# A change to a kernel

A Trainium2 kernel in raw Bass. Each change is traced through the code before it is run; then its result is given, and at the end why.

## The inputs

From the reference program:

~~~python
D_MODEL = 1024
BATCH = 1
SEQ = 256
DEPTH = 1
HEAD_DIM = 64
N_HEADS_DIL = 8
N_HEADS_MOBA = 8
N_HEADS_SELF = N_HEADS_DIL + N_HEADS_MOBA
DIL_WIDTH = N_HEADS_DIL * HEAD_DIM
MOBA_WIDTH = N_HEADS_MOBA * HEAD_DIM
MIX_WIDTH = DIL_WIDTH + MOBA_WIDTH
DILATION_PAIRS = ((128, 1), (512, 4), (2048, 16))
MOBA_BLOCK = 256
MOBA_TOPK = 3
MOBA_QCHUNK = 16
N_BUCKETS = 32
MAX_DISTANCE = 2048
N_MEM = 256
N_HEADS_MEM = 4
HEAD_DIM_MEM = D_MODEL // N_HEADS_MEM
D_FF = 2816
CONV_WIDTH = 3
EPS = 1e-6
NEG_INF = -1e30
DEPTH_2 = 2
GRID_W = 64
CTX_LEN = 256
N_Q_HEADS = 8
N_KV_HEADS = 2
GQA_GROUP = N_Q_HEADS // N_KV_HEADS
HEAD_DIM_2 = 128
ATTN_WIDTH = N_Q_HEADS * HEAD_DIM_2
KV_WIDTH = N_KV_HEADS * HEAD_DIM_2
ROPE_THETA = 10000.0
ROPE_FREQS = HEAD_DIM_2 // 4
Q_BLOCK = 128
ATTN_SCALE = 1.0 / math.sqrt(HEAD_DIM_2)
GMLP_WIDTH = D_MODEL
GMLP_GROUPS = 4
GMLP_GROUP_DIM = GMLP_WIDTH // GMLP_GROUPS
CHUNK = 128
CONV_WIDTH_2 = D_MODEL
CONV_KERNEL = 31
N_BRANCHES = 3
def setup_inputs(seed=0):
    out = dict(first_inputs(seed))
    for name, value in second_inputs(seed + 1).items():
        if name != "x":
            out[name + "_2"] = value
    return out
def setup_inputs(seed=0):
    import zlib
    import numpy as np
    out = dict(_drawn_inputs(seed))
    spreads = {}
    factors = {'g_out_dil': 4.975,
     'g_out_moba': 4.935,
     'g_cross': 8.0,
     'g_mem': 8.0,
     'g_ffn': 4.575,
     'conv_b': 6.783,
     'ctx_2': 2.95,
     'q_norm_g_2': 8.0,
     'k_norm_g_2': 8.0,
     'conv_b_2': 7.782,
     'conv_norm_b_2': 8.0}
    for name, (base, spread) in spreads.items():
        noise = np.random.default_rng([zlib.crc32(name.encode()), seed]).standard_normal(out[name].shape)
        drawn = base * np.exp(spread * noise) if base else spread * noise
        out[name] = __import__('jax').numpy.asarray(drawn.astype(out[name].dtype))
    for name, factor in factors.items():
        out[name] = (out[name] * factor).astype(out[name].dtype)
    return out
~~~

## The kernel

This version passes the check below. Parts that the changes do not touch are left out, as marked.

~~~python
import math
from contextlib import ExitStack
import numpy as np
import concourse.bass as bass
from concourse import mybir
F32 = mybir.dt.float32
F32R = mybir.dt.float32r
I32 = mybir.dt.int32
ALU = mybir.AluOpType
ACT = mybir.ActivationFunctionType
AX = mybir.AxisListType
P = 128
S = 256
D = 1024
KT = D // P
NQ = 4
NW = 512
EPS = 1e-6
# ... lines 19 to 23 left out
NT1 = FF1 // P
HEADS_MEM, HD_MEM = 4, 256
GRID_W, ROPE_THETA = 64, 10000.0
HD2, QH, KVH = 128, 8, 2
Q_OFF, K_OFF = 0, 1024
# ... lines 29 to 31 left out
LAYERS = 2
class Step:
    def __init__(self, kind, after=None, **args):
        self.kind, self.after = kind, after or {}
        self.of = args.get("of")
        self.l, self.s, self.h, self.g = args.get("l"), args.get("s"), args.get("h"), args.get("g")
        self.c, self.j, self.half = args.get("c"), args.get("j"), args.get("half")
        self.res, self.xn, self.src, self.dst = args.get("res"), args.get("xn"), args.get("src"), args.get("dst")
        self.slot, self.own, self.out = args.get("slot"), args.get("own"), args.get("out")
        self.scale, self.shift, self.imm, self.banks = (args.get(k) for k in ("scale", "shift", "imm", "banks"))
        self.ready, self.wait, self.tab, self.tk = (args.get(k) for k in ("ready", "wait", "tab", "tk"))
        self.rq, self.rk, self.gv, self.gu = (args.get(k) for k in ("rq", "rk", "gv", "gu"))
        self.job, self.taps, self.rb_free = (args.get(k) for k in ("job", "taps", "rb_free"))
        self.tap, self.last = args.get("tap"), args.get("last")
        self.po = args.get("po")
        self.gate, self.first = args.get("gate"), args.get("first")
        self.evac, self.w, self.n0, self.typ = (args.get(k) for k in ("evac", "w", "n0", "typ"))
        self.k0, self.nk, self.cols, self.units, self.aux = (args.get(k) for k in ("k0", "nk", "cols", "units", "aux"))
# ... lines 50 to 63 left out
def rope_constants():
    freqs = HD2 // 4
    row = np.repeat(np.arange(S // GRID_W), GRID_W).astype(np.float32)
    col = np.tile(np.arange(GRID_W), S // GRID_W).astype(np.float32)
# ... lines 68 to 71 left out
def make_plan():
    jobs = []
    def job(evac, w, n0, typ, slot, k0=0, nk=KT, n=NW, ready=None, **args):
        units = [[0, 1], [2, 3], [4, 5], [6, 7]] if nk == 8 else [[0, 1], [2, 3], [4], [5]]
        jb = Step("job", evac=evac, w=w, n0=n0, typ=typ, slot=slot, k0=k0, nk=nk, cols=n, units=units,
                             ready=ready or {}, aux=[[], [], [], []], **args)
        jobs.append(jb)
        return jb
    def put(jb, q, kind, **args):
        p = Step(kind, **args)
        jb.aux[q].append(p)
        return p
# ... lines 84 to 87 left out
    def transposed(jb, q, src, slot, ready, scale=None, shift=None, imm=1.0, banks=(0, 1, 2, 3)):
        return put(jb, q, "T", src=src, slot=slot, scale=scale, shift=shift, imm=imm, banks=banks,
                   after={"pe": ready})
    ada = [dict(l=l, c=c) for l in range(LAYERS) for c in range(6 * D // NW)]
    n_ada = [0]
    def ada_job():
        a = ada[n_ada[0]]
        n_ada[0] += 1
        return job("ada", f"ada{a['l']}", a["c"] * NW, "C", None, l=a["l"], c=a["c"], ready={0: [("pp_c4", None, 0, 1)]})
    a0 = ada_job()
    put(a0, 0, "pp_c")
    st_x = put(a0, 1, "pn_stat", res="x", xn="RB", after={"act": [("x_in", None, 0, 16)], "dve": [("x_in", None, 0, 16)]})
    a1 = ada_job()
# ... lines 101 to 111 stand in the diff
    j_qb = job("cp", "w_in", 1536, "W", 0, ready=u, dst=("RA", 0))
    j_qb.after = {"act": [("t_pe", t_m, 4, 4)]}
    j_kb = job("cp", "w_in", 2048, "W", 0, ready=u, dst=("RA", 1))
    j_vb = job("cp", "w_in", 2560, "A", 0, ready=u, dst=("Yc", 1))
    a3 = ada_job()
    um = quarters(t_m)
    j_km0 = job("cp", "w_kv", 0, "W", 1, ready=um, dst=("TT", 0))
    j_km1 = job("cp", "w_kv", 512, "W", 1, ready=um, dst=("TT", 1))
    a4 = ada_job()
# ... lines 121 to 127 stand in the diff
    for g in range(8):
        h = hosts[g]
        last = put(h, 0, "ba", g=g, ready=srcs[g // 4])
# ... lines 131 to 147 stand in the diff
    mas = []
    for h in range(HEADS_MEM):
        m = put(mh[h], 0, "ma", h=h, slot=1, ready=[("cp_done", j_q1, 1, 1)])
        put(mh[h], 3, "maT", of=m)
        put(mh[h + 1], 1, "maV", of=m)
        mas.append(m)
# ... lines 154 to 161 stand in the diff
        gj = job("cgate", "w_gate", c * NW, "W", 0, n=n, ready=quarters(t_f), c=c)
        uj = job("up", "w_up", c * NW, "W", 0, n=n, c=c, out=slot)
        uj.gate = gj
# ... lines 165 to 184 stand in the diff
        st = put(jb, q, "pn_stat", res=s, xn=xn, after={"act": wait, "dve": wait}, po=po)
        return transposed(jt, qt, xn, slot, [("pn_xn", st, 1, 1)], scale=("gs", l, s, which), shift=("sh", l, s, which))
    CONV_NAMES = ["kv", "q0", "q1", "ga1", "gg1", "gv0", "gv1", "gu0", "gu1", "gate0", "gate1", "branch0", "branch1", "gate2",
                  "gate3", "branch2"]
    CONV_AT = {"x": [2, 1, 0, 2, 0, 3, 3, 0, 3, 4, 4, 5, 6, 6, 6, 6], "c": [2, 2, 0, 2, 0, 2, 2, 0, 2, 3, 4, 6, 7, 6, 7, 6]}
    CONV_PE_AT = [(name, q) for name in ("gate2", "gate3", "branch2") for q in range(3)]
    def mixer(l, s, t_h, slots, tab=None, kvc=None):
# ... lines 192 to 194 left out
        J = {}
# ... lines 196 to 201 left out
        q0 = add("q0", "q", w, Q_OFF, "A", h_, c=0)
# ... lines 203 to 216 left out
        ba, bg, co = pair(0, "attn", a_), pair(1, "gmlp", b_), pair(2, "conv", b_)
        wo = [job("ycp", f"out{l}", j * NW, "A", a_, j=j) for j in range(2)]
# ... lines 219 to 222 left out
        else:
            tab = put(gg0, 0, "tab", l=l, s=s)
# ... lines 225 to 229 left out
        kv.after = {"act": [("gl_o", gg0, 1, 1)]}
        rk = put(q0, 0, "rk", of=kv, s=s, tab=tab)
        q0.after = {"act": [("rk_done", rk, 1, 1)]}
        tk = put(q1, 2, "tk", of=rk, own=own)
        rq0 = put(q1, 0, "rq", of=q0, s=s, tab=tab)
        q1.after = {"act": [("rq_done", rq0, 1, 1)]}
        tq0 = put(ga1, 0, "tq", of=rq0, banks=(0, 1))
        rq1 = put(gg1, 0, "rq", of=q1, s=s, tab=tab)
        ga1.after = {"act": [("tk_pe", tk, 1, 1)]}
        gg1.after = {"act": [("rq_done", rq1, 1, 1)]}
        hosts = [ga1, gg1, gv[0], gv[1], gu[0], gu[1], gates[0], gates[1], ba[0]]
# ... lines 241 to 267 left out
        sp = put(ba[0], 3, "spatial", l=l, of=gvn, gu=gu)
# ... lines 269 to 287 left out
        put(gates[4], 3, "ln_var", of=lm)
        lo = [put(gates[5], 1 + 2 * h, "ln_out", of=lm, l=l, slot=b_, half=h) for h in range(2)]
        co[0].ready = co[1].ready = {0: [("ln_lo", lo[0], 1, 1)], 2: [("ln_lo", lo[1], 1, 1)]}
        t1 = transposed(co[1], 2, "RA", a_, [("br_out", co[0], 1, 1)], imm=0.5, banks=(0, 1))
# ... lines 292 to 302 stand in the diff
        def up2(c):
            f1.append(f10 if f10 and c == 0 else job("relu2", f"ff1{l}", c * NW, "W", i_, c=c, out=(o1, o2)[(c // 2) % 2], ready=quarters(t)))
        def dn(k):
            rr = {0: [("r2_lo", f1[2 * k], 1, 1)], 2: [("r2_lo", f1[2 * k + 1], 1, 1)]}
            for n in range(2):
                f2.append(job("acc0" if k == 0 else "accy" if k == 3 else "acc", f"ff2{l}", n * NW, "A", (o1, o2)[k % 2], k0=k * KT, ready=rr, j=n))
                f2[-1].first_of, f2[-1].before = f2[n], f2[max(0, len(f2) - 3)]
        if f10:
            f10.ready = quarters(t)
        for step in (0, 1, 2, 3), "d0", (4, 5), "d1", (6, 7), "d2", "d3":
            if step[0] == "d":
                dn(int(step[1]))
            else:
                for c in step:
                    up2(c)
# ... lines 318 to 338 stand in the diff
    t_c1 = prenorm(f2[4], 0, f2[5], 0, 1, "c", 0, "RA", 0, po=po_c)
# ... lines 340 to 349 stand in the diff
    frees = dict(cp="cp_done", q="q_cp", kv="kv_cp", res="res_done", gelu="ge_out", glu_a="gl_a", glu_g="gl_th",
                 gate="ga_th", branch="br_out", relu2="r2_relu", acc0="ac_cp", acc="ac_add", accy="y_cp", ycp="y_cp",
                 cgate="cg_cp", up="up_mul", ada="ad_cp")
    bank = {}
# ... lines 354 to 356 left out
    def use(p, banks, after):
        p.bank_free = {b: bank[b] for b in banks if b in bank}
        for b in banks:
            bank[b] = after
    gb_reader, gb_count, conv_ops = None, 0, 0
    for jb in jobs + [None]:
        for p in ([x for q in jb.aux for x in q] if jb else tail):
# ... lines 364 to 380 left out
            elif k == "ba":
                use(p, (0, 1), ("ba_sb", p, 2, 2))
            elif k == "baT":
                use(p, (2, 3), ("ba_pt", p.of, 2, 2))
# ... lines 385 to 391 stand in the diff
                use(p, (1,), ("ma_pt", p.of, 1, 1))
            elif k == "maV":
                use(p, (2,), ("ma_lo", p.of, 1, 1))
            elif k == "modT":
# ... lines 396 to 440 left out
    for i, jb in enumerate(jobs):
        jb.i = i
        jb.two_back = jobs[i - 2] if i >= 2 else None
# ... lines 444 to 459 left out
def build(nc, A, out):
    jobs, tail = make_plan()
    with ExitStack() as ctx:
        def sb(name, shape, dt=F32):
            return ctx.enter_context(nc.sbuf_tensor(name, shape, dt))
        sem = {n: ctx.enter_context(nc.semaphore(n)) for n in SEMS}
# ... lines 466 to 472 left out
        ohi = sb("ohi", [P, 3, KT, S], F32R)
        olo = sb("olo", [P, 3, KT, S], F32R)
        chi = sb("chi", [P, KT, P], F32R)
        res = {"x": sb("xres", [P, 2 * D]), "c": sb("cres", [P, 2 * D])}
        RA, RB = sb("RA", [P, 2 * D]), sb("RB", [P, 2 * D])
        qT = sb("qT", [P, 8 * S])
        kvb = sb("kvb", [P, 4, 2 * S])
        Pb, PTb = sb("Pb", [P, 2, 2 * S]), sb("PTb", [P, 4 * S])
        AB = sb("AB", [P, 4 * S])
        GLP = sb("GLP", [P, KT, S + 2 * PAD2])
        Yc = sb("Yc", [P, 8 * S])
        TT = sb("TT", [P, 2, 4 * S])
        GB = sb("GB", [P, D])
        ident, ones = sb("ident", [P, P]), sb("ones", [P, P])
        C1, C2, CW = sb("C1", [P, P]), sb("C2", [P, 88]), sb("CW", [P, LAYERS, TAPS2 * KT])
# ... lines 488 to 492 left out
        MF = sb("MF", [48, 4, P])
        modc = sb("modc", [P, 4, 48])
        gsc = sb("gsc", [P, 4, 16])
        st = sb("st", [P, 16, 16])
# ... lines 497 to 499 left out
        aps = ctx.enter_context(nc.psum_tensor("aps", [P, 4, NW], F32))
        mod_dram = nc.dram_tensor("mod_dram", [LAYERS, 4, 6 * D], F32)
        grow_dram = nc.dram_tensor("grow_dram", [LAYERS, 2, 2, D], F32)
        toep_dram = nc.dram_tensor("toep_dram", [HEADS1, 384], F32)
        flat = {"RA": RA, "RB": RB, "qT": qT, "Yc": Yc, "xres": res["x"], "cres": res["c"]}
        def rows(t):
            return t[:, :].rearrange("p (m d) -> p m d", m=2)
        def bank(b):
            return aps[:, b, :]
        PR = Yc[:, 0:7 * P].rearrange("p (i c) -> p i c", i=7)
# ... lines 510 to 515 left out
        def column(spec, kt):
# ... lines 517 to 520 left out
            _, l, s, which = spec
# ... lines 522 to 525 left out
        def wait(eng, *events):
            for e in events:
                eng.wait_ge(sem[e[0]], value(e))
# ... lines 529 to 538 left out
        def tiles(ap, a):
            return ap.rearrange("p (a b) -> p a b", a=a)
        def t_step(p, b):
            if len(p.banks) == 4:
                return 1
            return 1 if b in (0, 3) else 3
# ... lines 545 to 551 stand in the diff
                    sp.dma_start(part(raw, jb, q), weight(jb, q)).then_inc(loaded[q], 16)
            wait(sp, ev("po_x", tail[0], 2, 2))
            sp.dma_start(out[0].rearrange("(m p) d -> p m d", p=P), rows(res["x"])).then_inc(sem["out_st"], 16)
            sp.wait_ge(sem["out_st"], 16)
        @block.gpsimd
        def _(pool):
            def load(dst, src, name):
                pool.dma_start(dst, src).then_inc(sem[name], 16)
            pool.memset(ident[:], 0.0).then_inc(sem["ident_ready"], 1)
# ... lines 561 to 586 stand in the diff
            load(MSK, A["mask"], "rb_in")
            load(cos2[:], A["cos2"].rearrange("(m p) d -> p m d", p=P), "cst_in")
            load(sinpm[:], A["sinpm"].rearrange("(m p) d -> p m d", p=P), "cst_in")
            def toep(p):
                pool.wait_ge(sem["tp_r"], 1)
                pool.dma_start(toep_dram.ap(), TR).then_inc(sem["tp_st"], 16)
                pool.wait_ge(sem["tp_st"], 16)
                for g in range(2):
                    bias_load(g)
            def bias_load(g):
                src = bass.AP(tensor=toep_dram, offset=g * 4 * 384, ap=[[1, P], [384, 4], [1, S]])
# ... lines 598 to 616 left out
            def mod_t(p):
# ... lines 618 to 620 left out
                for k in range(2):
                    pool.dma_start(grow_dram.ap()[p.l, v, k].rearrange("(r c) -> r c", c=P),
                                   MF[16 + 24 * k:24 + 24 * k, 3, :]).then_inc(sem["mf_st"], 16)
                pool.wait_ge(sem["mf_st"], 32 * (p.n + 1))
            def gb(p):
                if p.free:
                    wait(pool, p.free)
                if p.src[0] == "g_final":
                    src = A["g_final"]
                elif p.src[0] == "gmlp_g":
                    src = A["gmlp_norm_g"][p.src[1]]
                else:
                    _, l, s, k = p.src
                    src = grow_dram.ap()[l, 1 if s == "c" else 0, k]
                load(GB[:], src.partition_broadcast(P), "gb_in")
            def tab(p):
# ... lines 637 to 657 left out
        def _(pe):
            mm = nc.tensor.matmul
            def free(p):
                for e in p.bank_free.values():
                    wait(pe, e)
            def pp_c(p):
                pe.wait_ge(sem["ident_ready"], 2)
                pe.wait_ge(sem["c_in"], 32)
                nc.tensor.transpose(aps[:, 3, 0:16], PR[0:16, 6, :], ident[0:16, 0:16]).then_inc(sem["pp_pc"], 1)
            def pp(p):
                free(p)
                pe.wait_ge(sem["pr_in"], 16 * 24)
# ... lines 670 to 675 left out
            def toep(p):
                free(p)
                pe.wait_ge(sem["rb_in"], 48)
                mm(aps[0:HEADS1, 3, 0:384], tabT[:], OH, start=True, stop=True).then_inc(sem["tp_pe"], 1)
            def T(p):
                wait(pe, *p.after["pe"])
                src = rows(flat[p.src])
                for b in p.banks:
                    if b in p.bank_free:
                        wait(pe, p.bank_free[b])
# ... lines 686 to 690 left out
            def ba(p):
                free(p)
                wait(pe, *p.ready)
# ... lines 694 to 707 left out
            def baV(p):
                free(p)
                v = tiles(Yc[:, (p.of.g // 4) * 4 * S:(p.of.g // 4 + 1) * 4 * S], 2)
                for hh in range(2):
                    wait(pe, ev("ba_pt", p.of, 2, hh + 1))
                    h = 2 * (p.of.g % 4) + hh
                    o = aps[HD1 * hh:HD1 * hh + HD1, 0, 0:S]
                    mm(o, v[:, 0, h * HD1:(h + 1) * HD1], PTb[:, hh * 2 * S:hh * 2 * S + S], start=True, stop=False)
                    t = mm(o[:, P:S], v[:, 1, h * HD1:(h + 1) * HD1], PTb[:, hh * 2 * S + S:hh * 2 * S + S + P],
                           start=False, stop=True)
# ... lines 718 to 730 stand in the diff
                for m in range(2):
                    for i in range(2):
                        k = 2 * p.h + i
                        t = mm(aps[:, 0, m * S:(m + 1) * S], qT[:, k * S + m * P:k * S + m * P + P],
# ... lines 735 to 753 left out
            def mod_t(p):
                free(p)
                wait(pe, ev("mf_sum", p.of))
                nc.tensor.transpose(aps[:, 3, 0:48], MF[:, 0, :], ident[0:48, 0:48]).then_inc(sem["mf_pe"], 1)
# ... lines 758 to 776 left out
            def at(p):
                wait(pe, ev("tk_cp", p.tk), ev("tq_cp", p.rq))
                kv = p.h // (QH // KVH)
                for m in range(2):
                    wait(pe, p.bank_free[m])
# ... lines 782 to 845 left out
            def unit(jb, q):
                pe.wait_ge(lo_done[q], jb.i + 1)
                wait(pe, *jb.ready.get(q, []))
                if q == 0 and jb.two_back:
                    wait(pe, jb.two_back.free)
# ... lines 851 to 879 left out
        def _(act):
            A_ = nc.scalar.activation
            steps = [0]
            def link(ins):
                steps[0] += 1
                ins.then_inc(sem["act_step"], 1)
                act.wait_ge(sem["act_step"], steps[0])
            def squares(src, junk, line, name):
                for m in range(2):
                    A_(junk[:, m, :], src[:, m, :], ACT.Square, accum_out=st[:, line, m:m + 1]).then_inc(sem[name], 1)
            def pn_stat(p):
                wait(act, *p.after["act"])
                x, junk = rows(res[p.res]), rows(flat[p.xn])
                for m in range(2):
                    if p.po:
                        wait(act, ev("po_x", p.po, 2, m + 1))
                    A_(junk[:, m, :], x[:, m, :], ACT.Square, accum_out=st[:, p.n % 2, m:m + 1]).then_inc(sem["pn_ss"], 1)
# ... lines 897 to 899 left out
            def T(p):
                if p.scale:
                    wait(act, ("pp_cols", None, 0, 1) if p.scale[0] == "C1" else ("mf_c", None, 0, MODS[p.scale[1:3]] + 1))
                for b in p.banks:
                    wait(act, ev("t_pe", p, 4, b + 1))
                    if p.scale:
                        for i in range(2):
                            k = 2 * b + i
                            t = A_(ohi[:, p.slot, k, :], aps[:, b, i * S:(i + 1) * S], ACT.Identity,
                                   scale=column(p.scale, k), bias=column(p.shift, k) if p.shift else 0.0)
# ... lines 910 to 912 left out
            def pp_c(p):
                act.wait_ge(sem["pp_pc"], 1)
                A_(csb[:, 0, :], aps[:, 3, 0:16], ACT.Tanh, scale=0.5).then_inc(sem["pp_th"], 1)
# ... lines 916 to 924 left out
            def baT(p):
                for hh in range(2):
                    wait(act, ev("ba_tp", p.of, 2, hh + 1))
                    if p.n:
                        act.wait_ge(sem["ba_pv"], p.n)
                    A_(PTb[:, hh * 2 * S:hh * 2 * S + 3 * P], aps[:, 2 + hh, 0:3 * P], ACT.Copy).then_inc(sem["ba_pt"], 1)
            def baV(p):
# ... lines 932 to 944 stand in the diff
                if p.n:
                    act.wait_ge(sem["ma_tp"], p.n)
                for m in range(2):
                    t = A_(Pb[:, m, 0:S], aps[:, 0, m * S:(m + 1) * S], ACT.Exp, scale=HD_MEM ** -0.5,
                           bias=den[:, d0 + 2 + m:d0 + 3 + m], accum_out=den[:, d0 + 4 + m:d0 + 5 + m])
                t.then_inc(sem["ma_p"], 1)
            def maT(p):
# ... lines 952 to 954 left out
                A_(PTb[:, 0:2 * S], bank(1), ACT.Copy).then_inc(sem["ma_pt"], 1)
            def maV(p):
                wait(act, ev("ma_pv", p.of))
                A_(ohi[:, p.of.slot, 2 * p.of.h:2 * p.of.h + 2, :], tiles(bank(2), 2), ACT.Copy).then_inc(sem["ma_hi"], 1)
            def wsT_(p):
                act.wait_ge(sem["ws_pe"], p.n + 1)
                A_(wsT[:, :, :], tiles(bank(3), 4), ACT.Copy).then_inc(sem["ws_cp"], 1)
            def tq(p):
                wait(act, ev("tq_pe", p))
                c = p.of.of.c
                A_(qT[:, c * 4 * S:(c + 1) * 4 * S], aps[:, p.banks[0]:p.banks[0] + 2, :].rearrange("p a b -> p (a b)"),
                   ACT.Copy).then_inc(sem["tq_cp"], 1)
            def tk(p):
                wait(act, ev("tk_pe", p))
                A_(kvb[:, p.own, :], bank(2), ACT.Copy).then_inc(sem["tk_cp"], 1)
            def atE(p):
                p = p.of
                d0 = (p.n % 2) * 8
                nk = 2 * S if p.s == "x" else S
# ... lines 974 to 980 left out
            def atS(p):
                p = p.of
                d0 = (p.n % 2) * 8
                nk = 2 * S if p.s == "x" else S
# ... lines 985 to 988 left out
            def atT(p):
                nk = 4 * S if p.of.s == "x" else 2 * S
# ... lines 991 to 993 left out
                A_(PTb[:, 0:nk], aps[:, 2:4, :].rearrange("p a b -> p (a b)")[:, 0:nk], ACT.Copy).then_inc(sem["at_pt"], 1)
            def atH(p):
                wait(act, ev("at_pv", p.of))
                A_(ohi[:, p.of.slot, p.of.h, :], aps[:, 2, 0:S], ACT.Copy).then_inc(sem["at_hi"], 1)
# ... lines 998 to 1000 left out
            def conv0(p):
                wait(act, ev("gl_o", p.job))
# ... lines 1003 to 1006 left out
            def diag(p):
# ... lines 1008 to 1010 left out
                for i in range(4):
                    t = A_(Pb[:, p.n % 2, i * P:(i + 1) * P], ident[:], ACT.Copy,
                           scale=CW[:, p.l, p.tap * KT + 4 + i:p.tap * KT + 5 + i])
                t.then_inc(sem["dg_ready"], 1)
            def ln_mu(p):
                wait(act, ev("ln_d", p), p.rb_free)
                A_(RB[:], Yc[:], ACT.Square).then_inc(sem["ln_sq"], 1)
            def ln_out(p):
                wait(act, ev("ln_n", p.of))
                half = slice(p.half * 4 * S, (p.half + 1) * 4 * S)
# ... lines 1021 to 1027 left out
                A_(ohi[:, p.slot, 4 * p.half:4 * p.half + 4, :], tiles(RB[:, half], 4), ACT.Copy,
                   scale=0.5).then_inc(sem["ln_hi"], 1)
# ... lines 1030 to 1062 left out
            def relu2(jb, g):
                t_ = TT[:, jb.n % 2, :]
# ... lines 1065 to 1067 left out
            def relu2_hi(jb, g):
                t_ = TT[:, jb.n % 2, :]
# ... lines 1070 to 1100 left out
            def ada(jb, g):
# ... lines 1102 to 1135 left out
        def _(dve):
            tt, ts, stt = nc.vector.tensor_tensor, nc.vector.tensor_scalar, nc.vector.scalar_tensor_tensor
            steps = [0]
            conv_ops = [0]
            def link(ins):
                steps[0] += 1
                ins.then_inc(sem["dve_step"], 1)
                dve.wait_ge(sem["dve_step"], steps[0])
            def f32(x):
                return x.bitcast(F32)
            def rsqrt(y, x, t):
                link(ts(t.bitcast(I32), x.bitcast(I32), 1, None, ALU.logical_shift_right))
                link(ts(y.bitcast(I32), t.bitcast(I32), -1.0, MAGIC, ALU.mult, ALU.add))
                for _ in range(3):
                    link(tt(t, y, y, ALU.mult))
                    link(stt(t, t, -0.5, x, ALU.mult, ALU.mult))
                    link(stt(y, t, 1.5, y, ALU.add, ALU.mult))
# ... lines 1153 to 1160 left out
            def pn_stat(p):
                wait(dve, *p.after["dve"])
                if p.po:
                    wait(dve, ev("po_x", p.po, 2, 2))
# ... lines 1165 to 1169 left out
                t.then_inc(sem["pn_xn"], 1)
            def final(p):
# ... lines 1172 to 1174 left out
                dve.wait_ge(sem["gb_in"], 16 * p.gb)
# ... lines 1176 to 1179 left out
            def po(p):
                wait(dve, p.wait.free)
# ... lines 1182 to 1187 left out
                for m in range(2):
                    stt(x[:, m, :], y[:, m, :], w[:, m:m + 1], x[:, m, :], ALU.mult, ALU.add).then_inc(sem["po_x"], 1)
            def T(p):
                if p.scale:
                    wait(dve, ("pp_cols", None, 0, 1) if p.scale[0] == "C1" else ("mf_c", None, 0, MODS[p.scale[1:3]] + 1))
                for b in p.banks:
# ... lines 1194 to 1202 left out
                    elif p.scale:
                        for i in range(2):
                            k = 2 * b + i
                            t = stt(olo[:, p.slot, k, :], aps[:, b, i * S:(i + 1) * S], column(p.scale, k),
                                    f32(ohi[:, p.slot, k, :]), ALU.mult, ALU.subtract)
                    else:
# ... lines 1209 to 1215 stand in the diff
                c = csb[:, 1, :].rearrange("p (v k) -> p k v", v=2)
# ... lines 1217 to 1222 stand in the diff
                for l in range(LAYERS):
                    t = ts(CW[:, l, :], aps[:, 1 + l, 0:TAPS2 * KT], 0.5, None, ALU.mult)
                t.then_inc(sem["pp_cols"], 1)
            def toep(p):
                dve.wait_ge(sem["tp_pe"], 1)
                tt(TR, aps[0:HEADS1, 3, 0:384], MSK, ALU.add).then_inc(sem["tp_r"], 1)
            def ba(p):
# ... lines 1230 to 1245 left out
                for hh in range(2):
                    wait(dve, ev("ba_p", p, 2, hh + 1))
                    e = d0 + 8 + 2 * hh
                    link(nc.vector.reciprocal(den[:, e:e + 2], den[:, e - 4:e - 2]))
                    for m in range(2):
                        x = Pb[:, hh, 0:P] if m == 0 else Pb[:, hh, P:3 * P]
                        t = ts(x, x, den[:, e + m:e + m + 1], None, ALU.mult)
# ... lines 1253 to 1271 stand in the diff
                link(nc.vector.tensor_reduce(den[:, d0:d0 + 2], tiles(bank(0), 2), AX.X, ALU.max, negate=True))
                ts(den[:, d0 + 2:d0 + 4], den[:, d0:d0 + 2], HD_MEM ** -0.5, None, ALU.mult).then_inc(sem["ma_nm"], 1)
                wait(dve, ev("ma_p", p))
                link(nc.vector.reciprocal(den[:, d0 + 6:d0 + 8], den[:, d0 + 4:d0 + 6]))
# ... lines 1276 to 1278 left out
            def maV(p):
                wait(dve, ev("ma_hi", p.of))
                k = slice(2 * p.of.h, 2 * p.of.h + 2)
                tt(olo[:, p.of.slot, k, :], tiles(bank(2), 2), f32(ohi[:, p.of.slot, k, :]),
                   ALU.subtract).then_inc(sem["ma_lo"], 1)
            def modfin(p):
                dve.wait_ge(sem["mf_in"], 80 * (p.n + 1))
                link(tt(MF[:, 0, :], MF[:, 0, :], MF[:, 1, :], ALU.add))
                tt(MF[:, 0, :], MF[:, 0, :], MF[:, 2, :], ALU.add).then_inc(sem["mf_sum"], 1)
            def mod_t(p):
# ... lines 1289 to 1296 left out
                tt(MF[:, 3, :], MF[:, 3, :], MF[:, 0, :], ALU.mult).then_inc(sem["mf_r"], 1)
            def rope(p):
                wait(dve, p.free)
                dve.wait_ge(sem["gqk_in"], 32 * (p.tab.n + 1))
# ... lines 1301 to 1329 left out
            def rq(p):
                c = p.of.c
                wait(dve, ev("q_cp", p.of))
                dve.wait_ge(sem["gqk_in"], 32 * (p.tab.n + 1))
# ... lines 1334 to 1338 left out
            def rk(p):
                wait(dve, ev("kv_cp", p.of))
                dve.wait_ge(sem["gqk_in"], 32 * (p.tab.n + 1))
# ... lines 1342 to 1348 left out
            def at(p):
                d0 = (p.n % 2) * 8
                nk = 2 * S if p.s == "x" else S
# ... lines 1352 to 1399 left out
            def ln_var(p):
                wait(dve, ev("ln_vs", p))
                x, r, t_ = PTb[:, 0:S], PTb[:, S:2 * S], PTb[:, 2 * S:3 * S]
# ... lines 1403 to 1406 left out
            def ln_out(p):
                half, ks = slice(p.half * 4 * S, (p.half + 1) * 4 * S), slice(4 * p.half, 4 * p.half + 4)
# ... lines 1409 to 1435 left out
            def branch(jb, g):
# ... lines 1437 to 1440 left out
                if jb.first:
                    stt(x, gt, 1.0, tiles(g, 2), ALU.add, ALU.mult).then_inc(sem["br_out"], 1)
                else:
                    link(stt(tiles(TT[:, 0, :], 2), gt, 1.0, tiles(g, 2), ALU.add, ALU.mult))
                    dve.wait_ge(sem["br_out"], jb.n)
                    tt(x, x, tiles(TT[:, 0, :], 2), ALU.add).then_inc(sem["br_out"], 1)
            def relu2(jb, g):
                t_ = TT[:, jb.n % 2, :]
                wait(dve, ev("r2_relu", jb))
                tt(t_, t_, t_, ALU.mult).then_inc(sem["r2_sq"], 1)
            def relu2_lo(jb, g):
                t_ = TT[:, jb.n % 2, :]
                wait(dve, ev("r2_hi", jb), ev("r2_sq", jb))
                k = (jb.c % 2) * 4
                tt(olo[:, jb.out, k:k + 4, :], tiles(t_, 4), f32(ohi[:, jb.out, k:k + 4, :]), ALU.subtract).then_inc(sem["r2_lo"], 1)
            def acc(jb, g):
# ... lines 1457 to 1461 left out
                tt(y, y, tiles(g, 2), ALU.add).then_inc(sem["ac_add"], 1)
            def gain(jb, src):
                j = slice(jb.j * NW, (jb.j + 1) * NW)
                dve.wait_ge(sem["gb_in"], 16 * jb.gb)
# ... lines 1466 to 1471 left out
            def accy(jb, g):
# ... lines 1473 to 1475 left out
                tt(y, y, tiles(g, 2), ALU.add).then_inc(sem["y_add"], 1)
# ... lines 1477 to 1493 left out
            def cgate_silu(jb, g):
                n = jb.cols // P
                wait(dve, ev("cg_t", jb), ev("cg_v", jb))
                stt(AB[:, 0:n * S], TT[:, 1, 0:n * S], 1.0, Yc[:, 0:n * S], ALU.add, ALU.mult).then_inc(sem["cg_s"], 1)
            def up(jb, g):
# ... lines 1499 to 1502 left out
                tt(t0, AB[:, 0:n * S], g[:, 0:n * S], ALU.mult).then_inc(sem["up_mul"], 1)
            def up_lo(jb, g):
# ... lines 1505 to 1508 left out
                stt(olo[:, jb.out, k:k + n, :], tiles(t0, n), 0.5, f32(ohi[:, jb.out, k:k + n, :]), ALU.mult,
                    ALU.subtract).then_inc(sem["up_lo"], 1)
            evacs = dict(res=res_add, gelu=gelu, branch=branch, relu2=relu2, acc=acc, accy=accy, ycp=ycp, cgate=cgate, up=up)
            second = dict(gelu=gelu_out, relu2=relu2_lo, cgate=cgate_silu, up=up_lo, glu_g=glu_g)
# ... lines 1513 to 1520 stand in the diff
                if jb is None:
                    po(tail[0])
                    break
                nxt = jobs[jb.i + 1] if jb.i + 1 < len(jobs) else None
# ... lines 1525 to 1543 left out
def views(t):
    A = {k: t[k] for k in ("rel_bias", "g_final", "onehot", "mask", "cos2", "sinpm")}
    for k in ("x", "mem", "w_in", "g_mix", "g_out_dil", "g_out_moba", "w_out", "g_cross", "g_mem", "g_ffn", "w_gate", "w_up",
              "conv_w", "conv_b", "w_down"):
        A[k] = t[k][0]
# ... lines 1549 to 1552 left out
        A[k] = t[k + "_2"]
# ... lines 1554 to 1570 left out
~~~

## The check

Each version is built for the chip and then run in the instruction-level simulator with its race detector on. The run must end, and the outputs must be finite and agree with the reference within bounds. A version can fail by a data race, a semaphore race, a deadlock, NaN or inf, wrong values, a read of memory that it has not written, or a refusal by the build. The simulator fills memory that was never written with NaN and refuses most reads of bytes that still belong to an earlier tile. The race detector takes semaphore waits and drains, with what follows from them, as order. Queue order serves between TensorE's matmuls and transposes, except in the row-tile case below; on another engine it does not order a compute instruction's write after an earlier compute instruction's read, whatever the distance. It also counts as data races, when nothing orders them, two engines on one PSUM bank and 32-partition quadrant, reads included; two matmuls from different row tiles of one tiling mode into one bank and quadrant; and two Pool instructions in which different Q7 cores both read or both write the same 16 partitions, the cores being counted from each operand's start partition. A wait on an engine's compute instruction covers its earlier compute instructions. Most reads of SBUF or PSUM bytes last written under another tensor's name are refused, padding included.

## Change 1, to the kernel above

~~~diff
--- before.py
+++ after.py
@@ -101,11 +101,10 @@
     put(a1, 0, "pp")
     t_x = transposed(a1, 2, "RB", 0, [("pn_xn", st_x, 1, 1)], scale=("C1", 0))
     st_m = put(a1, 3, "pn_stat", res="c", xn="RA", after={"act": [("m_in", None, 0, 16)], "dve": [("m_in", None, 0, 16)]})
-    a2 = ada_job()
-    put(a2, 0, "toep")
-    t_m = transposed(a2, 2, "RA", 1, [("pn_xn", st_m, 1, 1)], scale=("C1", 8))
     u = quarters(t_x)
     j_qa = job("cp", "w_in", 0, "W", 0, ready=u, dst=("qT", 0))
+    put(j_qa, 1, "toep")
+    t_m = transposed(j_qa, 3, "RA", 1, [("pn_xn", st_m, 1, 1)], scale=("C1", 8))
     j_ka = job("cp", "w_in", 512, "W", 0, ready=u, dst=("qT", 1))
     j_va = job("cp", "w_in", 1024, "A", 0, ready=u, dst=("Yc", 0))
     j_va.after = {"act": [("pp_cols", None, 0, 1)]}
@@ -121,7 +120,6 @@
     j_vm0 = job("cp", "w_kv", 1024, "A", 1, ready=um, dst=("cres", 0))
     j_vm0.after = {"act": [("pn_xn", st_m, 1, 1)]}
     j_vm1 = job("cp", "w_kv", 1536, "A", 1, ready=um, dst=("cres", 1))
-    hosts = [j_qb, j_kb, j_vb, j_km0, j_km1, j_vm0, j_vm1]
     hosts = [j_qb, j_kb, j_vb, a3, j_km0, j_km1, j_vm0, j_vm1]
     srcs = {0: [("cp_done", j_va, 1, 1)], 1: [("cp_done", j_vb, 1, 1)]}
     last = None
@@ -131,17 +129,16 @@
         put(h, 2, "baT", of=last)
         put(h, 3, "baV", of=last)
     a5 = ada_job()
-    a6 = ada_job()
-    yn = put(a5, 0, "y_norm", slot=2)
+    put(j_km1, 1, "y_norm", slot=2, half=0)
+    put(a5, 1, "y_norm", slot=2, half=1)
     y_ready = {0: [("yn_lo", None, 0, 1)], 2: [("yn_lo", None, 0, 2)]}
     j_o0 = job("res", "w_out", 0, "A", 2, ready=y_ready, res="x")
     j_o1 = job("res", "w_out", 512, "A", 2, res="x")
-    def cross_norm(col, jb, wait_job, q0=0, jt=None, qt=2, slot=0):
-        st = put(jb, q0, "pn_stat", res="x", xn="RB",
+    def cross_norm(col, jb, wait_job):
+        st = put(jb, 0, "pn_stat", res="x", xn="RB",
                  after={"act": [("res_done", wait_job, 1, 1)], "dve": []})
-        return transposed(jt or jb, qt, "RB", slot, [("pn_xn", st, 1, 1)], scale=("C1", col))
-    a7, a8 = ada_job(), ada_job()
-    t_c = cross_norm(24, a7, j_o1, jt=a8, qt=0)
+        return transposed(jb, 2, "RB", 0, [("pn_xn", st, 1, 1)], scale=("C1", col))
+    t_c = cross_norm(24, ada_job(), j_o1)
     j_q0 = job("cp", "w_q", 0, "W", 0, ready=quarters(t_c), dst=("qT", 0))
     j_q1 = job("cp", "w_q", 512, "W", 0, dst=("qT", 1))
     mh = [ada_job() for _ in range(5)]
@@ -154,8 +151,7 @@
     j_mo0 = job("res", "w_o", 0, "A", 1, ready={q: [("ma_lo", mas[q], 1, 1)] for q in range(4)}, res="x")
     j_mo1 = job("res", "w_o", 512, "A", 1, res="x")
     put(mh[4], 3, "ctx_load", after={"pool": [("ma_pv", mas[3], 1, 1)]})
-    a14, a15 = ada_job(), ada_job()
-    t_f = cross_norm(32, a14, j_mo1, jt=a15, qt=0)
+    t_f = cross_norm(32, ada_job(), j_mo1)
     def gate_up(c):
         n = min(NW, FF1 - c * NW)
         slot = 1 + (c // 2) % 2
@@ -165,20 +161,19 @@
         return uj
     def down(k, ups, nk):
         r = {0: [("up_lo", ups[0], 1, 1)], 2: [("up_lo", ups[1], 1, 1)]}
-        return [job("res", "w_down", n * NW, "A", 1 + k % 2, k0=k * KT, nk=nk, ready=r, res="x") for n in range(2)]
+        jbs = []
+        for n in range(2):
+            jbs.append(job("res", "w_down", n * NW, "A", 1 + k % 2, k0=k * KT, nk=nk, ready=r, res="x"))
+            ada_job()
+        return jbs
     def mods(jb, jt, l, s):
         m = put(jb, 0, "modfin", l=l, s=s)
         put(jt, 0, "modT", of=m)
-    ups = [gate_up(0), gate_up(1)]
-    ada_job()
-    ups += [gate_up(2), gate_up(3)]
-    ada_job()
+    ups = [gate_up(c) for c in range(4)]
     mods(ups[2].gate, ups[2], 0, "c")
     mods(ups[3].gate, ups[3], 0, "x")
     d0 = down(0, ups[0:2], 8)
-    ada_job()
     ups += [gate_up(c) for c in range(4, 6)]
-    ada_job()
     d1 = down(1, ups[2:4], 8)
     d2 = down(2, ups[4:6], 6)
     def prenorm(jb, q, jt, qt, l, s, which, xn, slot, wait=(), po=None):
@@ -292,11 +287,11 @@
         t2 = transposed(wo[0], 1, "RA", a_, [("br_out", co[1], 1, 1)], imm=0.5, banks=(2, 3))
         wo[0].ready = {q: [lo_of(t1 if q < 2 else t2, q + 1)] for q in range(NQ)}
         wo[0].after = {"dve": [("ln_lo", lo[1], 1, 1)]}
-        return J, co, wo, lo[1], t2
-    def ffn(l, s, host, jt, wait, t2, slot):
-        po = put(host, 0, "po", res=s, wait=wait)
-        put(host, 0, "gb", src=("grow", l, s, 1))
-        return prenorm(host, 0, jt, 0, l, s, 1, "RB", slot, po=po)
+        return J, wo
+    def ffn(l, s, host, wait, slot, qs=(0, 1, 2)):
+        po = put(host, qs[0], "po", res=s, wait=wait)
+        put(host, qs[0], "gb", src=("grow", l, s, 1))
+        return prenorm(host, qs[1], host, qs[2], l, s, 1, "RB", slot, po=po)
     def mlp_jobs(l, s, t, slots, f10=None):
         i_, o1, o2 = slots
         f1, f2 = [], []
@@ -318,21 +313,17 @@
         return f1, f2
     t_next = prenorm(d1[1], 2, d2[0], 2, 0, "c", 0, "RA", 0, [("ctx_in", None, 0, 16), ("cp_done", j_q0, 1, 1)])
     put(d2[1], 1, "gb", src=("g_final",))
-    J, co, wo, lo, t2 = mixer(0, "c", t_next, (0, 1, 2))
+    J, wo = mixer(0, "c", t_next, (0, 1, 2))
     fin = Step("final", after={"act": [("res_done", d2[1], 1, 1)], "dve": [("res_done", d2[1], 1, 1)]})
     J["ga0"].aux[2].insert(0, fin)
-    fill = [ada_job() for _ in range(3)]
-    t = ffn(0, "c", fill[0], fill[0], wo[1], t2, 0)
+    t = ffn(0, "c", ada_job(), wo[1], 0)
     f1, f2 = mlp_jobs(0, "c", t, (0, 1, 2))
     t_next = prenorm(f2[4], 0, f2[5], 0, 0, "x", 0, "RA", 0, [("fin_x", None, 0, 1)])
     last_f2 = f2[-1]
-    J, co, wo, lo, t2 = mixer(0, "x", t_next, (0, 1, 2))
+    J, wo = mixer(0, "x", t_next, (0, 1, 2))
     po_c = Step("po", res="c", wait=last_f2)
     J["ga0"].aux[0].insert(0, po_c)
-    fill = []
-    while n_ada[0] < len(ada):
-        fill.append(ada_job())
-    t = ffn(0, "x", fill[0], fill[0], wo[1], t2, 0)
+    t = ffn(0, "x", ada_job(), wo[1], 0)
     f1, f2 = mlp_jobs(0, "x", t, (0, 1, 2))
     mods(f1[4], f1[5], 1, "c")
     mods(f2[2], f2[3], 1, "x")
@@ -340,10 +331,10 @@
     kvc = job("kv", "win1", K_OFF, "A", 0, ready=quarters(t_c1), own=0)
     tab = put(f2[6], 0, "tab", l=1, s="x")
     po = put(kvc, 0, "po", res="x", wait=f2[-1])
-    t_next = prenorm(kvc, 0, kvc, 0, 1, "x", 0, "RB", 1, po=po)
-    J, co, wo, lo, t2 = mixer(1, "x", t_next, (1, 0, 2), tab, kvc)
+    t_next = prenorm(kvc, 1, kvc, 3, 1, "x", 0, "RB", 1, po=po)
+    J, wo = mixer(1, "x", t_next, (1, 0, 2), tab, kvc)
     f10 = job("relu2", "ff11", 0, "W", 1, c=0, out=0)
-    t = ffn(1, "x", f10, f10, wo[1], t2, 1)
+    t = ffn(1, "x", f10, wo[1], 1, (0, 0, 0))
     f1, f2 = mlp_jobs(1, "x", t, (1, 0, 2), f10)
     tail = [Step("po", res="x", wait=f2[-1])]
     count = {}
@@ -385,7 +376,7 @@
             elif k == "baV":
                 use(p, (0,), ("ba_y", p.of, 1, 1))
             elif k == "y_norm":
-                use(p, (2, 3), ("yn_y", None, 0, 2))
+                use(p, (2,), ("yn_y", None, 0, p.half + 1))
             elif k == "ma":
                 use(p, (0,), ("ma_p", p, 1, 1))
             elif k == "maT":
@@ -545,7 +536,30 @@
         block = ctx.enter_context(nc.Block())
         @block.sync
         def _(sp):
+            def load(dst, src, name):
+                sp.dma_start(dst, src).then_inc(sem[name], 16)
+            def small_loads():
+                load(rows(res["x"]), A["x"].rearrange("(m p) d -> p m d", p=P), "x_in")
+                r = 0
+                for name in ("g_mix", "g_mem", "g_out_dil", "g_out_moba", "g_cross", "g_ffn", "conv_b"):
+                    n = A[name].shape[0] // P
+                    load(PR[r:r + n, 0, :], A[name].rearrange("(k p) -> k p", p=P), "pr_in")
+                    r += n
+                load(PR[r:r + 3 * NT1, 0, :], A["conv_w"].rearrange("t (k p) -> (t k) p", p=P), "pr_in")
+                for l in range(LAYERS):
+                    r = 44 * l
+                    for name in ("mix_pre_g", "ffn_pre_g", "conv_norm_g", "conv_norm_b", "conv_b_2"):
+                        load(PR[r:r + 8, 1, :], A[name][l].rearrange("(k p) -> k p", p=P), "pr_in")
+                        r += 8
+                    load(PR[r:r + 4, 1, :], A["gmlp_bs"][l], "pr_in")
+                    cw = A["conv_w_2"][l].rearrange("t (k p) -> (t k) p", p=P)
+                    for h in range(2):
+                        load(PR[0:124, 2 + 2 * l + h, :], cw[124 * h:124 * h + 124, :], "pr_in")
+            load(PR[0:8, 6, :], A["c"][0].rearrange("(k p) -> k p", p=P), "c_in")
+            load(PR[8:16, 6, :], A["c_ctx"].rearrange("(k p) -> k p", p=P), "c_in")
             for jb in jobs:
+                if jb.i == 1:
+                    small_loads()
                 for q in range(NQ):
                     if jb.i:
                         sp.wait_ge(lo_done[q], jb.i)
@@ -561,26 +575,8 @@
             pool.wait_ge(sem["ident_ready"], 1)
             pool.affine_select(out=ident[:], in_=ident[:], compare_op=ALU.not_equal, fill=1.0, base=0,
                                pattern=[[-1, P]], channel_multiplier=1).then_inc(sem["ident_ready"], 1)
-            load(PR[0:8, 6, :], A["c"][0].rearrange("(k p) -> k p", p=P), "c_in")
-            load(PR[8:16, 6, :], A["c_ctx"].rearrange("(k p) -> k p", p=P), "c_in")
-            load(rows(res["x"]), A["x"].rearrange("(m p) d -> p m d", p=P), "x_in")
             pool.memset(ones[:], 1.0 / D).then_inc(sem["ones_ready"], 1)
-            r = 0
-            for name in ("g_mix", "g_mem", "g_out_dil", "g_out_moba", "g_cross", "g_ffn", "conv_b"):
-                n = A[name].shape[0] // P
-                load(PR[r:r + n, 0, :], A[name].rearrange("(k p) -> k p", p=P), "pr_in")
-                r += n
-            load(PR[r:r + 3 * NT1, 0, :], A["conv_w"].rearrange("t (k p) -> (t k) p", p=P), "pr_in")
             load(rows(res["c"]), A["mem"].rearrange("(m p) d -> p m d", p=P), "m_in")
-            for l in range(LAYERS):
-                r = 44 * l
-                for name in ("mix_pre_g", "ffn_pre_g", "conv_norm_g", "conv_norm_b", "conv_b_2"):
-                    load(PR[r:r + 8, 1, :], A[name][l].rearrange("(k p) -> k p", p=P), "pr_in")
-                    r += 8
-                load(PR[r:r + 4, 1, :], A["gmlp_bs"][l], "pr_in")
-                cw = A["conv_w_2"][l].rearrange("t (k p) -> (t k) p", p=P)
-                for h in range(2):
-                    load(PR[0:124, 2 + 2 * l + h, :], cw[124 * h:124 * h + 124, :], "pr_in")
             pool.dma_start(tabT[:], A["rel_bias"].rearrange("h b -> b h"),
                            allow_slow_non_contiguous=True).then_inc(sem["rb_in"], 16)
             load(OH, A["onehot"], "rb_in")
@@ -718,13 +714,11 @@
                 t.then_inc(sem["ba_pv"], 1)
             def y_norm(p):
                 pe.wait_ge(sem["ones_ready"], 1)
-                for half in range(2):
-                    pe.wait_ge(sem["yn_sq"], half + 1)
-                    wait(pe, p.bank_free[2 + half])
-                    sq = Pb[:, :, :].rearrange("p a b -> p (a b)") if half == 0 else PTb[:]
-                    for k in range(4):
-                        t = mm(aps[:, 2 + half, 0:S], ones[:], sq[:, k * S:(k + 1) * S], start=k == 0, stop=k == 3)
-                    t.then_inc(sem["yn_ss"], 1)
+                pe.wait_ge(sem["yn_sq"], p.half + 1)
+                free(p)
+                for k in range(4):
+                    t = mm(aps[:, 2, 0:S], ones[:], AB[:, k * S:(k + 1) * S], start=k == 0, stop=k == 3)
+                t.then_inc(sem["yn_ss"], 1)
             def ma(p):
                 free(p)
                 wait(pe, *p.ready)
@@ -932,13 +926,15 @@
                 wait(act, ev("ba_pv", p.of))
                 A_(RB[:, p.of.g * S:(p.of.g + 1) * S], aps[:, 0, 0:S], ACT.Copy).then_inc(sem["ba_y"], 1)
             def y_norm(p):
-                act.wait_ge(sem["ba_y"], 8)
-                for half, sq in ((0, Pb[:, :, :].rearrange("p a b -> p (a b)")), (1, PTb[:])):
-                    A_(sq, RB[:, half * 4 * S:(half + 1) * 4 * S], ACT.Square).then_inc(sem["yn_sq"], 1)
-                for half in range(2):
-                    act.wait_ge(sem["yn_y"], half + 1)
-                    A_(ohi[:, p.slot, 4 * half:4 * half + 4, :], tiles(RB[:, half * 4 * S:(half + 1) * 4 * S], 4),
-                       ACT.Copy).then_inc(sem["yn_hi"], 1)
+                y = RB[:, p.half * 4 * S:(p.half + 1) * 4 * S]
+                act.wait_ge(sem["ba_y"], 4 * (p.half + 1))
+                if p.half:
+                    act.wait_ge(sem["yn_ss"], 1)
+                else:
+                    act.wait_ge(sem["tp_pe"], 1)
+                A_(AB[:], y, ACT.Square).then_inc(sem["yn_sq"], 1)
+                act.wait_ge(sem["yn_y"], p.half + 1)
+                A_(ohi[:, p.slot, 4 * p.half:4 * p.half + 4, :], tiles(y, 4), ACT.Copy).then_inc(sem["yn_hi"], 1)
             def ma(p):
                 d0 = (p.n % 2) * 8
                 wait(act, ev("ma_nm", p))
@@ -1209,7 +1205,6 @@
                         t = stt(o, tiles(bank(b), 2), p.imm, f32(ohi[:, p.slot, 2 * b:2 * b + 2, :]), ALU.mult, ALU.subtract)
                     t.then_inc(sem["t_lo"], t_step(p, b))
             def pp_c(p):
-                link(nc.vector.memset(chi[:, :, :].rearrange("p a b -> p (a b)").bitcast(F32), 0.0))
                 dve.wait_ge(sem["pp_th"], 1)
                 link(stt(csb[:, 1, :], csb[:, 0, :], 1.0, aps[:, 3, 0:16], ALU.add, ALU.mult))
                 link(ts(csb[:, 1, :], csb[:, 1, :], 0.5, None, ALU.mult))
@@ -1217,6 +1212,8 @@
                 link(nc.vector.tensor_copy(chi[:, :, 0:2], c))
                 tt(chi[:, :, 2:4], c, f32(chi[:, :, 0:2]), ALU.subtract).then_inc(sem["pp_c4"], 1)
             def pp(p):
+                link(nc.vector.memset(GLP[:, :, :].rearrange("p a b -> p (a b)"), 0.0))
+                link(nc.vector.memset(MF[:, :, :].rearrange("p a b -> p (a b)"), 1.0))
                 dve.wait_ge(sem["pp_pe"], 1)
                 nc.vector.tensor_copy(C1[:], aps[:, 0, 0:P])
                 nc.vector.tensor_copy(C2[:], aps[:, 0, P:P + 88])
@@ -1253,19 +1250,18 @@
                     t.then_inc(sem["ba_pn"], 1)
             def y_norm(p):
                 rs, x, t_ = GB[:, 0:S], GB[:, S:2 * S], GB[:, 2 * S:3 * S]
-                for half in range(2):
-                    dve.wait_ge(sem["yn_ss"], half + 1)
-                    link(ts(x, aps[:, 2 + half, 0:S], 2.0, EPS, ALU.mult, ALU.add))
-                    rsqrt(rs, x, t_)
-                    for k in range(4 * half, 4 * half + 4):
-                        y = RB[:, k * S:(k + 1) * S]
-                        t = stt(y, y, C1[:, 16 + k:17 + k], rs, ALU.mult, ALU.mult)
-                    t.then_inc(sem["yn_y"], 1)
-                for half in range(2):
-                    dve.wait_ge(sem["yn_hi"], half + 1)
-                    k = slice(4 * half, 4 * half + 4)
-                    tt(olo[:, p.slot, k, :], tiles(RB[:, half * 4 * S:(half + 1) * 4 * S], 4), f32(ohi[:, p.slot, k, :]),
-                       ALU.subtract).then_inc(sem["yn_lo"], 1)
+                dve.wait_ge(sem["yn_ss"], p.half + 1)
+                dve.wait_ge(sem["tp_st"], 16)
+                link(ts(x, aps[:, 2, 0:S], 2.0, EPS, ALU.mult, ALU.add))
+                rsqrt(rs, x, t_)
+                for k in range(4 * p.half, 4 * p.half + 4):
+                    y = RB[:, k * S:(k + 1) * S]
+                    t = stt(y, y, C1[:, 16 + k:17 + k], rs, ALU.mult, ALU.mult)
+                t.then_inc(sem["yn_y"], 1)
+                wait(dve, ("yn_y", None, 0, p.half + 1), ("yn_hi", None, 0, p.half + 1))
+                k = slice(4 * p.half, 4 * p.half + 4)
+                tt(olo[:, p.slot, k, :], tiles(RB[:, p.half * 4 * S:(p.half + 1) * 4 * S], 4), f32(ohi[:, p.slot, k, :]),
+                   ALU.subtract).then_inc(sem["yn_lo"], 1)
             def ma(p):
                 d0 = (p.n % 2) * 8
                 wait(dve, ev("ma_s", p))
@@ -1513,8 +1509,7 @@
             def split(jb, q):
                 dve.wait_ge(hi_done[q], jb.i + 1)
                 tt(part(wlo, jb, q), part(raw, jb, q), f32(part(whi, jb, q)), ALU.subtract).then_inc(lo_done[q], 1)
-            link(nc.vector.memset(GLP[:, :, :].rearrange("p a b -> p (a b)"), 0.0))
-            link(nc.vector.memset(MF[:, :, :].rearrange("p a b -> p (a b)"), 1.0))
+            link(nc.vector.memset(chi[:, :, :].rearrange("p a b -> p (a b)").bitcast(F32), 0.0))
             for q in range(NQ):
                 split(jobs[0], q)
             for jb in jobs + [None]:
~~~

### Trace

1. Hunks in order.
- Plan head: `a2` goes; `toep` moves to `j_qa` q1 and `t_m` to `j_qa` q3 (RA, slot 1, banks 0-3).
- A dead `hosts` line goes.
- `a6` goes; `y_norm` becomes two steps, `j_km1` q1 and `a5` q1. `cross_norm` takes one host, so `a7, a8` become one `ada_job()`.
- `a14, a15` become one.
- `down` appends an `ada_job()` after each of its two jobs; four standalone `ada_job()` calls go.
- `mixer` returns two values; `ffn` takes one host and quarters.
- `fill` (three jobs, then a `while n_ada[0] < len(ada)` drain) becomes one `ada_job()` at each place. `kvc` puts statistics at q1 and the transpose at q3.
- `y_norm` uses bank 2 only.
- SP takes the x, c and PR loads; Pool loses them.
- PE and ACT `y_norm` use AB for the squares; PE, ACT and DVE `y_norm` take one half at a time.
- `chi` memset moves to the DVE start; GLP and MF memsets move to `pp`.

2. PR loads. `pe.wait_ge(sem["pr_in"], 16 * 24)` needs 24 DMAs. SP issues 7 names, one `conv_w`, then per layer 5 names + `gmlp_bs` + 2 halves = 8. So 7 + 1 + 16 = 24. `c_in` gets two DMAs, 32, as awaited. `small_loads` runs at `jb.i == 1`, before that job's `lo_done` waits, so it does not depend on `pp`. The count closes.

3. Memsets. `chi` is zeroed through `link` before the first split, and `pp_c` writes columns 0:4 later on DVE after that wait. GLP and MF are zeroed with `link` in `pp`, before `pp_cols`. Could a modfin load reach MF before the memset? `modfin` is first hosted on `ups[2].gate`, dozens of jobs later. Its Pool load lines are left out, so its exact wait cannot be quoted, but any wait on ada results there depends on splits that DVE does after `pp`.

4. `toep` and `t_m` in `j_qa`. `toep` uses bank 3 and `t_m` follows two quarters later; PE does `free(p)` and tests `p.bank_free[b]` for every bank. `j_qa` itself reads slot 0, while `t_m` writes slot 1. RA is next written by `j_qb`, guarded by `("t_pe", t_m, 4, 4)`. The bias Pool loads after `tp_st` still precede `ba` g=0 in `j_qb`. No cycle appears: `t_m` needs `st_m` from `a1`, its banks freed by `t_x` and `toep`, and `pp_cols`, all from earlier steps.

5. `y_norm`, half 0. `hosts` gives g=3 to `a3` and g=5 to `j_km1`. At `j_km1` q1, `baV` of g=4 has been issued, so `act.wait_ge(sem["ba_y"], 4)` can be met. ACT squares RB[0:4S] into AB and raises `yn_sq` to 1; PE multiplies into bank 2 and raises `yn_ss` to 1; DVE scales RB and raises `yn_y` to 1; ACT copies to `ohi`; DVE writes `olo`. Each wait is met by an earlier link of this chain. `baT` for g=5 then takes bank 2 with its bank-free event `yn_y` 1.

6. `y_norm`, half 1, in `a5` after g=7. Is AB overwritten while PE reads half 0? ACT waits `yn_ss` 1, set by the last of PE's four matmuls. Is GB rewritten while DVE's earlier `stt` reads `rs`? The line `wait(dve, ("yn_y", None, 0, p.half + 1), ...)` waits out those reads. The homes of OH, MSK and TR are in left-out lines. The waits on `tp_pe` before AB and `tp_st` before GB cover the toep readers, and `rb_in` 48 covers the loads before `tp_pe`. These close.

7. Cross norm and feed-forward hosts. `pn_stat` writes RB only after `res_done` of `j_o1`, which comes after both `yn_lo` increments. `ffn` keeps po, statistics and transpose in order at q0, q1, q2, and `f10` gets all three at q0, as its own `ready` needs. For `kvc`, the transpose at q3 writes slot 1 while `kvc` reads slot 0.

8. Ada jobs counted. The list `ada` has LAYERS * (6 * 1024 // 512) = 2 * 12 = 24 entries, consumed only by `ada_job()`. First the old plan, to see whether left-out lines consume any: a0 to a8 = 9, `mh` 5 gives 14, a14 and a15 give 16, the four standalone calls give 20, `fill` three gives 23. The drain must then yield at least one, since `fill[0]` is used. Both layer-0 mixer calls lie before that drain, so they consumed none in the passing code, and the drain took index 23.

9. New plan: a0, a1, a3, a4, a5 = 5. `cross_norm(24, ada_job())` gives 6. `mh` gives 11. `cross_norm(32, ada_job())` gives 12. `down` is called three times with two each: 14, 16, 18. `ffn(0, "c", ada_job(), ...)` gives 19, `ffn(0, "x", ada_job(), ...)` gives 20. `mlp_jobs`, `gate_up` and the last layer call none. The total is 20, and the drain is gone. Could a mixer supply four? Step 8 rules that out for an unconditional call; only a condition on a counter in left-out lines could do it, and nothing printed hints at one.

10. What is missing: indices 20 to 23, that is l=1, c=8 to 11, columns 4096 to 6143 of `ada1`. Layer 0 is whole: 12 jobs exist by the second cross norm, before `mods(ups[2].gate, ...)`. For layer 1, `mods(f1[4], f1[5], 1, "c")` and `mods(f2[2], f2[3], 1, "x")` still run a `modfin`, and layer 1 still uses the second norm's modulation (`ffn(1, "x", ...)`, `("grow", l, s, 1)`).

11. How it shows. The columns of `mod_dram` for l=1 get no write. DVE's `dve.wait_ge(sem["mf_in"], 80 * (p.n + 1))` expects Pool's five loads. Pool's `modfin` lines and the ada store are left out. If Pool waits for a whole layer's stores, a count for 24 jobs, it stays at the count of 20; DVE then waits on `mf_in`, PE on `mf_sum`, and everything stops. If Pool does not count whole layers, the loads fetch DRAM never written and NaN or a refused read follows. A load of a complete layer of modulation rows needs all its stores awaited, so a fixed per-layer count is the more natural form.

12. Weighing. The rearranged `y_norm`, its AB and GB reuse, the bank 2 reuse and the SP loads close. The fault that the printed lines show is the loss of four ada jobs, independent of schedule. A stall at the layer-1 `modfin` is forecast as the first failure, with unwritten DRAM reads as the alternative.

Verdict before the run: it deadlocks (chance of passing: 5 in 100).

### Result

The version deadlocked.

~~~text
DeadlockException: Deadlock detected!
simulate(): machine quiescent with 15 timeline(s) still parked — deadlock:
  Core 0: PL is stuck at I-1609 (EventSemaphore, just before kernel.py:573): ad_st (Sem162) is 320 and must be >= 384. Everything found on this core that adds to it has run; PL I-1607 (DMACopy, kernel.py:652) is the last in program order.
  Core 0: SP is stuck at I-1100 (DMACopy, kernel.py:566): unit_
~~~

## Trying a fix

Steps 9 to 11 found this fault. On the PL line `ad_st` is 320, which is 16 times the 20 jobs of step 9, and 384 is 16 times 24. Nothing remains to raise it. The SP line is cut. Consuming the four leftover entries before layer 1's `modfin` closes it.

~~~diff
--- before.py
+++ after.py
@@ -324,5 +324,8 @@
     po_c = Step("po", res="c", wait=last_f2)
     J["ga0"].aux[0].insert(0, po_c)
-    t = ffn(0, "x", ada_job(), wo[1], 0)
+    host = ada_job()
+    while n_ada[0] < len(ada):
+        ada_job()
+    t = ffn(0, "x", host, wo[1], 0)
     f1, f2 = mlp_jobs(0, "x", t, (0, 1, 2))
     mods(f1[4], f1[5], 1, "c")
~~~

The host takes index 19 and the loop takes 20 to 23, so 24 stores bring `ad_st` to 384 before the `modfin` steps on `f1[4]` and `f2[2]`. Runs of adjacent ada jobs already occur in `mh`, and the single host with its quarters is kept. The remaining risk lies in layer 1, which the stalled run did not finish: the `kvc` transpose at quarter 3 and `f10` are still unproved. A pass is likely. Chance of passing: 85 in 100.

The patched version passed the check.

The run confirms that consuming the whole `ada` list lets the program finish with correct values in the simulator; the patched version was not run on a chip. It cures the fault by computing and storing the missing columns, and its lines change no wait. The stores that raise `ad_st` and Pool's wait on it stand in left-out lines, so the 16 per job is read from the totals in the message. Given up is the removal of the drain: four ada jobs stand in a row behind the host. The run does not test `kvc`'s new quarters or `f10` alone.

## Why change 1 failed

The rule comes from the code and the message: a wait's count must not exceed the increments that the plan issues. Before the change the loop `while n_ada[0] < len(ada):` guaranteed this, because it issued whatever the earlier hosts had left. A chip would hang too: the Trainium skill's page "Debugging Trainium Hangs" names unsatisfiable semaphore waits as a cause.

The trace in hindsight. The forecast was right, and by the real cause. Steps 8 to 10 decided it, and they hold.

Step 11 rested on left-out Pool lines and left open a stall or a read of unwritten DRAM; the result settles it as a stall, with Pool itself parked on `ad_st`. Its order of DVE on `mf_in` and PE on `mf_sum` is likely, but the printed part of the message does not show it. Steps 3 and 6 also leaned on left-out lines, for the MF loads and for the homes of OH, MSK and TR. Step 3 is wrong in one detail, which the verdict does not rest on: GLP is zeroed, but the memset of MF writes 1.0. The patched version keeps the rearranged `y_norm` and the moved loads and memsets and passes, so the simulator found no fault in them together.

To carry over. When a change moves or removes calls that draw from a fixed work list, and drops the loop that drained it, recount the calls against the list's length and against the semaphore totals that wait for the whole list.
